# A change to a kernel

A Trainium2 kernel in raw Bass. Each change is traced through the code before it is run; then its result is given, and at the end why.

## The inputs

From the reference program:

~~~python
D_MODEL = 1024
BATCH = 1
SEQ = 256
DEPTH = 2
N_META = 16
N_MIXERS = 2
N_A_LAYERS = (DEPTH + 1) // 2
N_B_LAYERS = DEPTH // 2
DA_HEADS = 8
DA_HEAD_DIM = D_MODEL // (2 * DA_HEADS)
DA_V_DIM = 2 * DA_HEAD_DIM
Q_BLOCK = 128
SUBLN_EPS = 1e-5
RW_HEAD_DIM = 64
RW_HEADS = D_MODEL // RW_HEAD_DIM
RW_DECAY_LORA = 64
RW_AAA_LORA = 64
RW_GATE_LORA = 160
RW_N_MIX = 6
RW_LNX_EPS = 64e-5
D_FF = 2816
N_EXPERTS = 8
TOP_K = 2
D_FF_EXPERT = 3584
LN_EPS = 1e-5
DEEPNORM_ALPHA = (2.0 * DEPTH) ** 0.25
DEEPNORM_BETA = (8.0 * DEPTH) ** -0.25
N_HEADS = 8
HEAD_DIM = 128
ATTN_WIDTH = N_HEADS * HEAD_DIM
IDX_HEADS = 16
IDX_DIM = 64
TOPK_MAX = 256
D_RNN = 1408
RNN_BLOCKS = 16
RNN_BLOCK_DIM = D_RNN // RNN_BLOCKS
CONV_WIDTH = 4
LRU_C = 8.0
ROPE_THETA = 10000.0
NORM_EPS = 1e-6
SPLIT_SIZES = (ATTN_WIDTH, ATTN_WIDTH, ATTN_WIDTH, ATTN_WIDTH,
               IDX_HEADS * IDX_DIM, IDX_DIM, IDX_HEADS,
               D_RNN, D_RNN, D_MODEL, D_MODEL)
N_IN = sum(SPLIT_SIZES)
def setup_inputs(seed=0):
    out = dict(first_inputs(seed))
    for name, value in second_inputs(seed + 1).items():
        if name != "x":
            out[name + "_2"] = value
    return out
def setup_inputs(seed=0):
    import zlib
    import numpy as np
    out = dict(_drawn_inputs(seed))
    spreads = {}
    factors = {'attn_lam_q1': 3.078,
     'attn_lam_k2': 6.847,
     'attn_subln_g': 3.672,
     'rw_a0': 3.207,
     'rw_k_k': 4.384,
     'rw_lnx_g': 4.879,
     'rw_lnx_b': 3.946,
     'moe_b_router': 3.097,
     'norm_g_2': 3.511,
     'conv_b_2': 3.013,
     'b_rg_2': 8.0,
     'b_ig_2': 8.0,
     'final_g_2': 2.776}
    for name, (base, spread) in spreads.items():
        noise = np.random.default_rng([zlib.crc32(name.encode()), seed]).standard_normal(out[name].shape)
        drawn = base * np.exp(spread * noise) if base else spread * noise
        out[name] = __import__('jax').numpy.asarray(drawn.astype(out[name].dtype))
    for name, factor in factors.items():
        out[name] = (out[name] * factor).astype(out[name].dtype)
    return out
~~~

## The kernel

This version passes the check below. Parts that the changes do not touch are left out, as marked.

~~~python
import concourse.bass as bass
from concourse import mybir
from collections import Counter
import numpy as np
F32 = mybir.dt.float32
I32 = mybir.dt.int32
F32R = mybir.dt.float32r
ALU = mybir.AluOpType
ACT = mybir.ActivationFunctionType
AX = mybir.AxisListType.X
MUL, ADD, SUB, MAX = ALU.mult, ALU.add, ALU.subtract, ALU.max
D = 1024
KC = 8
NMETA = 16
SEQ = 256
T = NMETA + SEQ
ALPHA = 4.0 ** 0.25
QT = [(0, 96), (96, 96), (192, 80)]
CH = 55
NCH = 5
# ... lines 21 to 35 left out
PARAMS = [("ln_g", 32), ("ln_b", 32), ("subln", 1), ("mu", 96), ("w0", 16), ("a0", 16), ("k_k", 8), ("k_a", 8),
# ... lines 37 to 43 left out
NPAR = _o
NC_RW = TS + 9 * 56 + 8
NC_B2 = 256 + 512
O_Q, O_K, O_V, O_GA, O_IQ, O_IK, O_XR, O_GR, O_MA, O_MB = 0, 1024, 2048, 3072, 4096, 5120, 5200, 6608, 8016, 9040
SIGNALS = {event: name for name, events in {
    "ln": "ln_centred ln_var ln_sq ln_root ln_scaled",
    "attn": "lam_dots lam_exp subln subln_r subln_o subln_root at_sq attn_v scores row_max diff exps turned aq ak av v_rows",
    "attn_mm": "v_rows_mm scores_mm turned_mm attn_v_mm subln_mm subln_o_mm",
    "k_norm": "k_k k_sq k_norm k_norm_root k_norm_r k_spread",
    "k_norm_mm": "k_norm_mm k_spread_mm",
    "lora": "lora lora_h gate_h",
# ... lines 55 to 61 stand in the diff
    "route_mm": "by_expert_mm logits_mm ht_mm count_mm rank_mm rows_mm",
    "b": "iq ik iwt plus plus_exp plus_log xr xr_zero q k iw conv rot spun scored log_a roots_in lru_out rnn_in mb gr ga ma bv lru "
         "index decays roots gated squared",
    "b_mm": "rot_mm index_mm lru_mm iw_mm b_scores_mm b_turned_mm b_o_mm",
    "b_attn": "b_max b_exps b_shares b_scores b_turned b_o o_hi o_lo b_top hc_hi hc_lo rnn ma_gate",
    "b_out": "out_a out m_sum m_hi m_lo",
    "rms": "rms_sum rms_sq rms_root hn",
    "tables": "angles sines",
    "moe": "at_rows to_rows go_rows h_rows parted summed merged picks picked xe gate_row rank_row scattered mh mh_hi y_hi y_lo slots dense_in dense_out",
    "moe_mm": "merged_mm row_mm picked_mm xe_mm scattered_mm mh_mm slots_mm dense_mm dense_out_mm"}.items() for event in events.split()}
class Engine:
    def __init__(self, name, e, sem, known, counted):
        self.name, self.e, self.sem, self.known, self.counted = name, e, sem, known, counted
        self.count, self.passed, self.last, self.side = Counter(), {}, None, ""
        self.piece = Counter()
    def sig(self, event, *key, sem=None, by=1):
        s = sem or f"{SIGNALS.get(event, event)}{self.side}_{self.name}"
        self.count[s] += by
        self.last = self.counted[(event, *key)] = (s, self.count[s])
        return self.sem(s), by
    def own(self):
        return self.sig("order", self.name, self.side, self.count[f"order{self.side}_{self.name}"])
    def also(self, event, *key):
        self.counted[(event, *key)] = self.last
    def wait_ge(self, token):
        if token is None or self.passed.get(token[0], 0) >= token[1]:
            return
        self.passed[token[0]] = token[1]
        self.e.wait_ge(self.sem(token[0]), token[1])
    def at(self, event, *key):
        if not self.known:
            return None
        return self.known[(event, *key)]
class Stream:
    def __init__(self, name, slots, parts, after=None):
        self.name, self.slots, self.parts, self.after = name, slots, parts, after
        self.loads, self.pieces, self.of = [], [], {}
    def add(self, key, pairs, views=()):
# ... lines 100 to 112 left out
    def freed(self, m):
        before = m - len(self.slots)
# ... lines 115 to 118 left out
        return ("lo", self.name, pieces[-1]) if pieces else ("direct", self.name, before)
# ... lines 120 to 127 left out
def build(nc, A, out, known=None, stages=99):
# ... lines 129 to 146 left out
    PAR, CB = tile("PAR", NPAR), tile("CB", 592)
# ... lines 148 to 151 left out
    PARTS_AT = top[0]
    PARTS = [(tile(f"wh{i}", D, F32R), tile(f"wl{i}", D, F32R)) for i in range(NPART)]
    ARENA = top[0]
    PS = nc.alloc_psum_tensor("PS", [128, 8, 512], F32)
# ... lines 156 to 162 left out
    by_head = CB[:, 448:576].rearrange("p (f h) -> p f h", f=KC)
    def par(name, i=0, n=1, p=128):
        o = POFF[name] + i
        return PAR[0:p, o:o + n]
    turn, holder, bank_of = [0], {}, {}
    def bank(event, *key, b=None):
        if b is None:
            b = turn[0] % 8
            turn[0] += 1
        before, holder[b] = holder.get(b), (event, *key)
        bank_of[(event, *key)] = b
        return b, before
    def cols_view(n):
        return lambda slot: slot[:, 0:KC * n].rearrange("p (k n) -> p k n", k=KC)
    def by_cols(st, key, W, c0, n, step=128):
# ... lines 178 to 189 left out
    def projection(st, key, W, c0, n, step=128):
# ... lines 191 to 209 left out
    SA = Stream("A", RAW, PARTS, after=SQ)
# ... lines 211 to 215 left out
    unsplit(SA, "rv", A["rw_w_rkv"][0, 2], 0, D)
    low_rank(SA, "w_lora", "rw_w1", "rw_w2")
    low_rank(SA, "a_lora", "rw_a1", "rw_a2")
# ... lines 219 to 258 left out
        return pe.sig("used", st.name, n, sem=f"used_{st.name}")
    def project_unit(pe, st, event, i, m, X, Tn, x_event=None, b=None):
        n, (wh, wl) = piece(pe, st)
        b, before = bank(event, i, b=b)
        if before:
            pe.wait_ge(pe.at(*before))
        for k in range(KC):
            if x_event:
                pe.wait_ge(pe.at(*x_event, k))
# ... lines 268 to 279 stand in the diff
        for k in range(KC):
            if x_event:
                pe.wait_ge(pe.at(*x_event, k))
            for i, m, b in zip(units, ms, bs):
                c = i % 2 * 128
                t = pe.e.matmul(PS[:, b, 0:Tn], cols_view(256)(st.slot(m))[:, k, c:c + 128], X[:, k, :], start=k == 0,
                                stop=k == KC - 1)
                if k == KC - 1:
                    t.then_inc(*pe.sig("unsplit_mm", event, i))
                    pe.also(event + ".mm", i)
                    if i % 2:
                        pe.also("direct", st.name, m)
    def project_units(pe, st, event, items, X, Tn, x_event, banks=None):
        taken = []
        for j, (event, i) in enumerate(items):
            b, before = bank(event, i, b=banks[j] if banks else None)
            taken.append((event, i, b, before, *piece(pe, st)))
        for event, i, b, before, n, w in taken:
            if before:
                pe.wait_ge(pe.at(*before))
        def row(k, b, w):
            return mm3(pe.e, PS[:, b, 0:Tn], w[0][:, k, :], w[1][:, k, :], X[0][:, k, :], X[1][:, k, :], k == 0, k == KC - 1)
        for k in range(KC - 2):
            pe.wait_ge(pe.at(*x_event, k))
# ... lines 304 to 306 left out
        for event, i, b, before, n, w in taken:
            for k in range(KC - 2, KC):
                pe.wait_ge(pe.at(*x_event, k))
                t = row(k, b, w)
            t.then_inc(*used(pe, st, n))
            pe.also(event + ".mm", i)
        yield
    def contract_pe(pe, st, event, nf, X, Tn, x_event=None, banks=None, layer=None):
        def key(i):
            return i if layer is None else (layer, i)
        for half in range(2):
# ... lines 318 to 320 left out
            for g0 in range(0, nf, 2):
                n, (wh, wl) = piece(pe, st)
                g1 = min(g0 + 2, nf)
                for f in range(g0, g1):
                    if x_event:
                        pe.wait_ge(pe.at(*x_event, f))
                    for j in range(4):
# ... lines 328 to 330 left out
                        t = mm3(pe.e, PS[:, bs[j][0], 0:Tn], wh[:, f - g0, c], wl[:, f - g0, c], X[0][:, f, :],
                                X[1][:, f, :], f == 0, f == nf - 1)
                        if f == nf - 1 and j < 3:
                            t.then_inc(*pe.sig("contracted", st.name, n, j))
                            pe.also(event + ".mm", key(4 * half + j))
                t.then_inc(*used(pe, st, n))
                if g1 == nf:
                    pe.also(event + ".mm", key(4 * half + 3))
# ... lines 339 to 344 left out
        b, before = bank("busy", *key, b=at)
# ... lines 346 to 350 left out
    def norm_pe(pe, key, after, Tn=T):
        b, before = bank("ln_sum", key)
        if before:
            pe.wait_ge(pe.at(*before))
        for k in range(KC):
            pe.wait_ge(pe.at(after, k))
            t = pe.e.matmul(PS[:, b, 0:Tn], ones, H[:, k, 0:Tn], start=k == 0, stop=k == KC - 1)
        t.then_inc(*pe.sig("ln_mm", key, "sum"))
        b, before = bank("ln_var", key)
        if before:
            pe.wait_ge(pe.at(*before))
        for k in range(KC):
            pe.wait_ge(pe.at("ln_sq", key, k // 2))
            t = pe.e.matmul(PS[:, b, 0:Tn], ones, LNQ[:, k, 0:Tn], start=k == 0, stop=k == KC - 1)
        t.then_inc(*pe.sig("ln_mm", key, "var"))
        busy_pe(pe, 5, key)
    def norm_act(act, key, hi=None, st=None):
# ... lines 368 to 377 left out
        for k in range(KC):
            act.wait_ge(act.at("ln_scaled", key, k))
            if hi:
                act.e.activation(hi[:, k, :], LNQ[:, k, :], ACT.Identity, bias=par("ln_b", key * 8 + k)).then_inc(
                    *act.sig("x_hi", "ln", key, k))
            act.e.activation(H[:, k, :], LNQ[:, k, :], ACT.Identity, bias=par("ln_b", key * 8 + k)).then_inc(
                *act.sig("h", key, k))
    def norm_dve(dve, key, x=None, st=None):
# ... lines 386 to 391 left out
        dve.also("ln_sum", key)
# ... lines 393 to 397 left out
        e.reciprocal(LNR, LNS).then_inc(*dve.own())
        dve.wait_ge(dve.last)
        def low_of(k):
            dve.wait_ge(dve.at("x_hi", "ln", key, k))
            e.scalar_tensor_tensor(x[1][:, k, :], LNQ[:, k, :], par("ln_b", key * 8 + k), x[0][:, k, :].bitcast(F32), ADD,
                                   SUB).then_inc(*dve.sig("x_lo", "ln", key, k))
        for k in range(KC):
            e.scalar_tensor_tensor(LNQ[:, k, :], H[:, k, :], par("ln_g", key * 8 + k), LNR, MUL, MUL).then_inc(
# ... lines 406 to 410 left out
    def split_act(act, event, x, hi, ev=None):
# ... lines 412 to 523 left out
    def attention_act(act):
# ... lines 525 to 536 left out
        e.activation(lam[:, 0:2], lam[:, 0:2], ACT.Exp).then_inc(*act.sig("lam_exp"))
# ... lines 538 to 548 left out
        def exps(n):
            h, i = ITEMS[n]
            qn, s = QT[i][1], n % NP_
            act.wait_ge(act.at("row_max", n))
            for c in range(2):
                t = e.activation(at_e[s][0:qn, c, :], at_s[s][0:qn, c, :], ACT.Exp, bias=at_x[s][0:qn, 2 + c:3 + c],
                                 scale=0.125, accum_out=at_x[s][0:qn, 4 + c:5 + c])
            t.then_inc(*act.sig("exps", n))
# ... lines 557 to 569 left out
        for i in range(len(UNITS) + 8):
# ... lines 571 to 581 left out
            if 0 <= n < len(ITEMS):
                exps(n)
# ... lines 584 to 593 left out
    def attention_dve(dve):
# ... lines 595 to 619 left out
        def first(n):
# ... lines 621 to 625 left out
            if n >= NP_:
                dve.wait_ge(dve.at("exps", n - NP_))
# ... lines 628 to 631 left out
            dve.also("scores", n, 1)
# ... lines 633 to 636 left out
        def second(n):
# ... lines 638 to 640 left out
            dve.wait_ge(dve.at("exps", n))
# ... lines 642 to 644 left out
            e.reciprocal(x_[:, 6:8], x_[:, 4:6]).then_inc(*dve.own())
# ... lines 646 to 669 left out
        e.reciprocal(r8, n8).then_inc(*dve.own())
        dve.wait_ge(dve.last)
        e.tensor_scalar(r8, r8, 0.8, None, MUL).then_inc(*dve.sig("subln_r"))
        for h in range(8):
            dve.wait_ge(dve.at("subln_o_mm", h))
            e.scalar_tensor_tensor(at_o[:, h, :], at_o[:, h, :], par("subln"), ps("subln_o", h), MUL, MUL).then_inc(
# ... lines 676 to 740 left out
    U = [tile3(f"rw{i}", KC, TS) for i in range(14)]
    rw_r, rw_k, rw_v, rw_kk = U[0:4]
    rw_a, rw_c, rw_s = U[4:6], U[6:8], U[8:10]
    KA, BE = [U[10], U[12]], [U[11], U[13]]
    KE, RE = [rw_c[0], rw_s[1]], [rw_s[0], rw_c[1]]
    cst = tile("c_rw", NC_RW)
    gh = tile3("rw_gh", 2, T)
    n16, r16, rw_l = tile("n16", T)[0:16], tile("r16", T)[0:16], tile("rw_l", T)
    fac = [tile3(f"rw_fac{n}", KC, NCH) for n in range(2)]
# ... lines 750 to 756 left out
    MIXED = {2: of_u("mix2", 11), 3: of_u("mix3", 4), 4: of_u("mix4", 5), 5: of_u("mix5", 0)}
    for n, i in enumerate((0, 1)):
        MIXED[i] = at_offset(f"mix{i}", PARTS_AT + n * 12288, KC * T).rearrange("p (a b) -> p a b", a=KC)
    rw_l2 = at_offset("rw_l2", PARTS_AT + 27136, T)
    less_ka = at_offset("less_ka", PARTS_AT + 28224, KC)
    rw_q = at_offset("rw_q", PARTS_AT + 21024, 4 * T).rearrange("p (a b) -> p a b", a=4)
    rw_y, bonus = rw_k, rw_a[0]
    po_q, po_v = of_u("po_q", 6), of_u("po_v", 7)
    po_y = [of_u("po_yh", 8, F32R), of_u("po_yl", 9, F32R)]
    BL = 14
    CB_ = 4 * BL
    z_at = [RAW_AT]
    def scan_tile(name, cols, at=None):
# ... lines 770 to 774 left out
    def heads3(name, n, at=None):
# ... lines 776 to 782 left out
    PAD = scan_tile("sc_pad", BL * 128)
    LBC, XC, TMP = [scan_tile(f"sc_{x}", 2 * BL * BL) for x in ("lb", "xc", "tm")]
# ... lines 785 to 793 left out
    KAPPA = float(np.exp(-0.5))
# ... lines 795 to 797 left out
    def by_chunk(x):
        return x[:, :, 0:NCH * CH].rearrange("p f (c t) -> p f c t", t=CH)
# ... lines 800 to 845 left out
    def rwkv_pe(pe):
        e = pe.e
        def spread(b, f):
            for x in range(2):
                h = 2 * f + x
                t = e.matmul(PS[64 * x:64 * x + 64, b, 0:T], ident[0:16, h:h + 1].to_broadcast([16, 64]), r16, start=True,
                             stop=True)
            return t
        unsplit_units(pe, SA, "rv", range(4), MIXED[2], T, ("mixed", 2))
        for u in range(4, 8):
            unsplit_units(pe, SA, "rv", [u], MIXED[2], T)
        def lora_in(key, i):
            m = SA.of[key]
            w1v = SA.slot(m)[:, 0:D].rearrange("p (k q) -> p k q", k=KC)
            pe.wait_ge(pe.at("raw", "A", m))
            b, before = bank("lora_h", key)
            pe.wait_ge(pe.at(*before))
            for k in range(KC):
# ... lines 864 to 906 stand in the diff
            b, before = bank("k_spread", f)
            pe.wait_ge(pe.at(*before))
            spread(b, f).then_inc(*pe.sig("k_spread_mm", f))
        def half(h):
            return 64 * (h % 2), h // 2
        def take(event, *key, b=None):
            b, before = bank(event, *key, b=b)
            pe.wait_ge(pe.at(*before))
            return b
        def first(g):
            d, ci = groups[g]
            t = slice(ci * CH, ci * CH + CB_)
            a_, b_ = (BE[0], KE[0]) if d == 0 else (KE[1], BE[1])
            pe.wait_ge(pe.at("prep", d, "be"))
            pe.wait_ge(pe.at("prep", d, "ke"))
# ... lines 922 to 937 left out
        def back(w):
# ... lines 939 to 944 left out
            for i in range(BL):
                x = e.transpose(PS[:, 4 + i // 4, i % 4 * 128:i % 4 * 128 + n], PAD[0:n, i * 128:(i + 1) * 128], ident[0:n, 0:n])
# ... lines 947 to 979 left out
        def pre(g):
            d, ci = groups[g]
            t = slice(ci * CH, ci * CH + CB_)
            pe.wait_ge(pe.at("prep", d, "ka"))
            pe.wait_ge(pe.at("prep", d, "re"))
            for nm, a_, b_ in (("akp", KA, KE), ("arp", KA, RE), ("abq", BE, RE)):
# ... lines 986 to 991 left out
            for nm, src in (("kt", KA[d]), ("bt", BE[d]), ("vt", rw_v)):
# ... lines 993 to 1000 left out
        def res(g):
            d, ci = groups[g]
            t = slice(ci * CH, ci * CH + CB_)
# ... lines 1004 to 1007 left out
            for h in range(16):
                p, f = half(h)
                o = PS[p:p + CB_, b, f * 64:(f + 1) * 64]
                e.matmul(o, AKP[g % 2][p:p + CH, f, :], VT[ci][p:p + CH, f, :], start=True, stop=False)
# ... lines 1012 to 1022 left out
        def out(g):
            d, ci = groups[g]
            t = slice(ci * CH, ci * CH + CH)
# ... lines 1026 to 1028 left out
            for h in range(16):
                p, f = half(h)
                o, q_ = PS[p:p + 64, b, f * 64:f * 64 + CH], slice(p, p + CH)
                e.matmul(o, sm[d][p:p + 64, f, :], RE[d][p:p + 64, f, t], start=True, stop=False)
                e.matmul(o, VT[ci][q_, f, :], ARP[g % 2][q_, f, 0:CH], start=False, stop=False)
                x = e.matmul(o, RU[g % 2][q_, f, :], ABQ[g % 2][q_, f, 0:CH], start=False, stop=True)
            x.then_inc(*pe.sig("scan_mm", "y", g))
        def grow(g):
# ... lines 1037 to 1039 left out
            for h in range(16):
                p, f = half(h)
                o, q_ = PS[p:p + 64, b, f * 64:(f + 1) * 64], slice(p, p + CH)
# ... lines 1043 to 1045 left out
        for u in range(8):
            unsplit_units(pe, SA, "r", [u], MIXED[0], T, ("mixed", 0))
# ... lines 1048 to 1053 left out
        pe.wait_ge(pe.at("bonus"))
        for c in range(4):
            for f in (2 * c, 2 * c + 1):
                take("bonus_v", c, b=f)
                t = e.matmul(PS[:, f, 0:T], blk, bonus[:, f, 0:T], start=True, stop=True)
# ... lines 1059 to 1066 left out
        for f in range(KC):
            pe.wait_ge(pe.at("y_sq", f // 2))
            t = e.matmul(PS[0:16, b, 0:T], by_head[:, f, :], po_q[:, f, :], start=f == 0, stop=f == KC - 1)
# ... lines 1070 to 1084 left out
        for f in range(KC + 2):
# ... lines 1086 to 1091 left out
            if f + 2 == KC:
                pe.also("direct", "A", m)
# ... lines 1094 to 1096 left out
    def rwkv_act(act):
# ... lines 1098 to 1100 left out
            e.activation(dst[:, u, 0:T], ps(what, u), ACT.Copy).then_inc(*act.sig(what, u))
        for u in range(8):
            evacuated("rv", rw_v, u)
        for key, func, x in (("w_lora", ACT.Tanh, rw_l), ("a_lora", ACT.Copy, rw_l2)):
            act.wait_ge(act.at("lora_mm", key))
            e.activation(x, ps("lora_h", key), func).then_inc(*act.sig("lora_h", key))
        def lora(key, dst, bias):
            for f in range(KC):
                for n in range(2):
# ... lines 1110 to 1123 stand in the diff
            if f >= 4:
                act.wait_ge(act.at("k_norm_mm", f - 4))
            e.activation(rw_q[:, f % 4, :], rw_kk[:, f, 0:T], ACT.Square).then_inc(*act.sig("k_sq", f))
# ... lines 1127 to 1142 stand in the diff
        for u in range(8):
            evacuated("r", rw_r, u)
        def solve(w, part):
            if part < 2:
                return
            act.wait_ge(act.at("solved", w))
            if w:
                act.wait_ge(act.at("scan_mm", "back", w - 1))
            for k in range(4):
                o = PAD.rearrange("p (i h r) -> p i h r", i=BL, h=2)[:, :, :, k * BL:(k + 1) * BL]
                for h in range(2):
                    i = XC.rearrange("p (h r i) -> p h i r", h=2, r=BL)
                    x = e.activation(o[:, :, h, :], i[:, h], ACT.Copy, scale=of_block(k))
# ... lines 1156 to 1165 left out
        def pre(g):
            d, ci = groups[g]
            for nm, dst, sc_ in (("kt", KT[g % 2], 1.0), ("bt", BT[g % 2], -1.0), ("vt", VT[ci], 1.0)):
# ... lines 1169 to 1171 left out
                if nm == "vt" and g == 1:
                    act.wait_ge(act.at("bonus.kd"))
                if nm == "vt" and g in (2, 3, 4):
                    act.wait_ge(act.at("bonus"))
                e.activation(dst, ps64(nm, g), ACT.Copy, scale=sc_).then_inc(*act.sig(nm, g))
# ... lines 1177 to 1195 left out
        e.activation(n16, n16, ACT.Sqrt).then_inc(*act.sig("y_var_root"))
# ... lines 1197 to 1206 left out
    def of_block(k, sign=0):
        o = TS + 9 * CB_ + 4 * sign + k
# ... lines 1209 to 1217 left out
    def rwkv_dve(dve):
        e = dve.e
        def mix(i, k):
            X = MIXED[i][:, k, :]
            e.scalar_tensor_tensor(X, rw_e[:, k, 1:T + 1], par("mu", 48 + i * 8 + k), H[:, k, :], MUL, SUB).then_inc(*dve.own())
            dve.wait_ge(dve.last)
            e.scalar_tensor_tensor(X, rw_e[:, k, 0:T], par("mu", i * 8 + k), X, MUL, SUB).then_inc(*dve.sig("mixed", i, k))
# ... lines 1225 to 1228 left out
            e.tensor_scalar(rw_e[:, r, 0:1], H[:, r, 0:1], -1.0, None, MUL)
            e.tensor_copy(rw_e[:, r, T:T + 1], H[:, r, T - 1:T]).then_inc(*dve.own())
            dve.wait_ge(dve.last)
            mix(2, k)
            mix(2, k + 1)
        for x in (rw_r, rw_k, rw_v, rw_kk, *rw_a, *rw_c):
            e.memset(x[:, :, T:TS], 0.0)
        e.tensor_scalar(less_ka, par("k_a", 0, 8), -1.0, 1.0, MUL, ADD).then_inc(*dve.sig("less_ka"))
        for i in (3, 4, 1, 5, 0):
# ... lines 1238 to 1250 stand in the diff
        def half_k(d, f):
            r = slice(f, f + 4)
            dve.wait_ge(dve.at("k_part", d, f + 3))
            dve.wait_ge(dve.at("k", f + 3))
            e.tensor_tensor(rw_a[d][:, r], rw_a[d][:, r], rw_k[:, r], MUL).then_inc(*dve.sig("prep", d, "kd"))
            dve.wait_ge(dve.last)
# ... lines 1257 to 1276 stand in the diff
        dve.wait_ge(dve.last)
        for h in range(2):
            o = h * BL * BL
            x = e.memset(XC[:, o:o + BL * BL:BL + 1], 1.0)
        x.then_inc(*dve.sig("scan_zero"))
        for f in range(KC):
            dve.wait_ge(dve.at("k_spread_mm", f))
            e.tensor_tensor(rw_kk[:, f, 0:T], rw_kk[:, f, 0:T], ps("k_spread", f), MUL).then_inc(*dve.sig("k_spread", f))
        dve.wait_ge(dve.last)
        for d in range(2):
# ... lines 1287 to 1294 stand in the diff
            for d in range(2):
                dve.wait_ge(dve.at("exp", d, "re"))
                e.tensor_tensor(RE[d][:, r], RE[d][:, r], rw_r[:, r], MUL).then_inc(*dve.sig("prep", d, "re"))
        received(0, 4)
        def first(g):
            dve.wait_ge(dve.at("scan_mm", "first", g))
            if g >= 8:
                dve.wait_ge(dve.at("scan_mm", "upd", g - 8))
            e.tensor_tensor(NX[g % 8], ps56("first", g), mask("upper"), MUL).then_inc(*dve.sig("first", g))
        def forward(w):
# ... lines 1305 to 1314 left out
            for b in range(4):
                dve.also("forward.bank", w, b)
        def solve(w, part):
            xc = XC.rearrange("p (h i j) -> p h i j", h=2, i=BL)
# ... lines 1319 to 1329 left out
        def level(g, l, part):
# ... lines 1331 to 1335 left out
            elif l:
# ... lines 1337 to 1340 left out
                dve.also(nm, g, 1)
# ... lines 1342 to 1345 left out
        def pre(g):
            d, ci = groups[g]
            for nm, dst, mk in (("akp", AKP, f"strict{d}"), ("arp", ARP, f"incl{d}"), ("abq", ABQ, f"neg{d}")):
                dve.wait_ge(dve.at("scan_mm", nm, g))
                if g == 1:
                    dve.wait_ge(dve.at("bonus.kd"))
# ... lines 1352 to 1354 left out
        def out(g):
            d, ci = groups[g]
            yv, src = rw_y[:, :, ci * CH:ci * CH + CH], ps64("y", g)[:, :, 0:CH]
# ... lines 1358 to 1363 left out
        def grow(g):
# ... lines 1365 to 1368 left out
            e.tensor_tensor(sm[d], sm[d], bc(fac[d][:, :, ci if d == 0 else ci - 1], [128, KC, 64], 2), MUL).then_inc(
# ... lines 1370 to 1391 left out
        e.tensor_scalar(n16, ps("y_var", p=16), 1.0 / 64, 64e-5, MUL, ADD).then_inc(*dve.sig("y_var"))
        low(dve, SA)
        dve.wait_ge(dve.at("y_var_root"))
        e.reciprocal(r16, n16).then_inc(*dve.sig("y_var_r"))
# ... lines 1396 to 1398 left out
        for f in range(KC):
            dve.wait_ge(dve.at("y_norm_mm", f))
            e.scalar_tensor_tensor(y[:, f, :], y[:, f, :], par("lnx_g", f), ps("y_norm", f), MUL, MUL).then_inc(
                *dve.sig("y_norm", f))
            dve.wait_ge(dve.last)
            e.scalar_tensor_tensor(y[:, f, :], y[:, f, :], par("lnx_b", f), po_v[:, f, :], ADD, ADD).then_inc(*dve.own())
# ... lines 1405 to 1407 left out
            dve.also("y_out", f)
# ... lines 1409 to 1415 left out
    def rwkv_pool(pool):
        e = pool.e
        pool.wait_ge(pool.at("prep", 1, "re"))
        pool.wait_ge(pool.at("r", 7))
        e.tensor_tensor(bonus, rw_a[0], rw_a[1], ADD).then_inc(*pool.sig("bonus.kd"))
        pool.wait_ge(pool.last)
        e.tensor_tensor(bonus, bonus, rw_r, MUL).then_inc(*pool.own())
        pool.wait_ge(pool.last)
        e.tensor_tensor(bonus, bonus, bc(par("r_k", 0, 8), [128, KC, TS], 2), MUL).then_inc(*pool.sig("bonus"))
# ... lines 1425 to 1481 left out
    def load_moe(sp):
# ... lines 1483 to 1485 left out
        elif m == len(EARLY):
            sp.wait_ge(sp.at("direct", "A", SA.of["router"]))
# ... lines 1488 to 1500 left out
        seen, before = dict(x.passed), {s: x.count[s] for s in shared}
# ... lines 1502 to 1512 left out
        b, before = bank(what, pe.side, e_)
# ... lines 1514 to 1518 left out
    def moe_pe(pe):
# ... lines 1520 to 1523 left out
        b, before = bank("by_expert")
# ... lines 1525 to 1529 left out
        pe.also("direct", "A", m)
# ... lines 1531 to 1544 left out
        b, before = bank("count")
# ... lines 1546 to 1574 left out
    def dense_pe(pe):
# ... lines 1576 to 1578 left out
        for e_ in range(NE):
            for g, j in ((g, j) for g in range(NG) for j in range(2)):
# ... lines 1581 to 1591 left out
                pe.also("dense_mm", e_, 4 * g + 3, j)
            for half in range(2):
# ... lines 1594 to 1605 left out
                for j in range(4):
                    pe.also("dense_out_mm", e_, 4 * half + j)
# ... lines 1608 to 1649 left out
    def sparse_pe(pe):
# ... lines 1651 to 1704 left out
        for e_ in range(NE):
            xh, xl = xe[e_ % 2]
            for g in range(NG):
                for what in ("gate", "up"):
# ... lines 1709 to 1716 left out
                    pe.also(what + ".mm", "s", e_, g)
                    if what == "gate" and g:
                        turned(e_, g - 1)
            for hf in range(2):
# ... lines 1721 to 1734 left out
                pe.also("y_moe.mm", e_, hf)
        scatter(NE - 1)
    def sparse_act(act):
# ... lines 1738 to 1761 left out
        def row(e_, hf):
# ... lines 1763 to 1776 left out
            e.activation(Yh[0:CAP, c], ps("y_moe", e_, hf, p=CAP, n=512), ACT.Copy, scale=gs[0:CAP, 0:1]).then_inc(
# ... lines 1778 to 1782 left out
        def parted(i):
# ... lines 1784 to 1786 left out
            e.activation(YR[0][0:qn, i, :], YR[0][0:qn, i, :], ACT.Copy, scale=rt_[i][0:qn, 34:35]).then_inc(
# ... lines 1788 to 1821 left out
    def sparse_dve(dve):
# ... lines 1823 to 1836 left out
        def gathered(e_):
            xh, xl = xe[e_ % 2]
            for hf in range(2):
# ... lines 1840 to 1843 left out
                dve.also("xe", e_, hf)
        def row(e_, hf):
# ... lines 1846 to 1849 left out
            dve.also("y_moe", e_, hf)
        def scatter(e_):
            for f in range(KC):
# ... lines 1853 to 1856 left out
                dve.also("scattered", e_, f)
# ... lines 1858 to 1905 left out
    def route_rows(dve):
        e = dve.e
        X = [(i, rt_[i][0:qn], sc[i][0:qn], qn) for i, (q0, qn) in enumerate(QT)]
        ab = [x[:, 32:34] for i, x, s, qn in X]
        for i, x, s, qn in X:
# ... lines 1911 to 1913 left out
        for i, x, s, qn in X:
# ... lines 1915 to 1917 left out
        for i, x, s, qn in X:
# ... lines 1919 to 1922 left out
        for i, x, s, qn in X:
# ... lines 1924 to 1926 left out
        for i, x, s, qn in X:
# ... lines 1928 to 1934 left out
        for i, x, s, qn in X:
# ... lines 1936 to 1941 left out
        for i, x, s, qn in X:
# ... lines 1943 to 1967 left out
    def moe_act(act):
        e = act.e
        for i, (q0, qn) in enumerate(QT):
            x = sc[i][0:qn]
            act.wait_ge(act.at("top_logit", i))
            e.activation(x[:, 24:32], x[:, 0:8], ACT.Exp, bias=x[:, 16:17], accum_out=x[:, 17:18]).then_inc(*act.sig("odds", i))
# ... lines 1974 to 1983 left out
        norm_act(act, 3, st=SB if stages > 4 else None)
    def moe_dve(dve):
        e = dve.e
        X = [sc[i][0:qn] for i, (q0, qn) in enumerate(QT)]
        b = bank_of["logits",]
        own = [None] * 3
# ... lines 1990 to 1995 left out
        for i, x in enumerate(X):
            e.tensor_tensor(x[:, 0:8], PS[0:QT[i][1], b, i * NE:(i + 1) * NE], par("b_router", 0, 8, QT[i][1]), ADD).then_inc(
                *dve.sig("logits"))
            own[i] = dve.last
        for i, x in enumerate(X):
# ... lines 2001 to 2003 left out
        for i, x in enumerate(X):
            dve.wait_ge(own[i])
            e.tensor_scalar(x[:, 16:17], x[:, 8:9], -1.0, None, MUL).then_inc(*dve.sig("top_logit", i))
        for i, x in enumerate(X):
            dve.wait_ge(dve.at("odds", i))
            e.reciprocal(x[:, 18:19], x[:, 17:18]).then_inc(*dve.own())
            own[i] = dve.last
        for i, x in enumerate(X):
# ... lines 2012 to 2014 left out
        for i, x in enumerate(X):
# ... lines 2016 to 2018 left out
        for i, x in enumerate(X):
# ... lines 2020 to 2024 left out
        for i, x in enumerate(X):
# ... lines 2026 to 2028 left out
        for i, x in enumerate(X):
# ... lines 2030 to 2032 left out
        for i, x in enumerate(X):
            e.reciprocal(x[:, 20:21], x[:, 19:20]).then_inc(*dve.own())
            own[i] = dve.last
        for i, x in enumerate(X):
# ... lines 2037 to 2040 left out
        for i, x in enumerate(X):
# ... lines 2042 to 2066 left out
        norm_dve(dve, 3, st=SB if stages > 4 else None)
# ... lines 2068 to 2089 left out
    score, bias = tile3("b_score", 2, SEQ), tile3("b_bias", 2, SEQ)
# ... lines 2091 to 2193 left out
        b, before = bank("rms_sum", l)
# ... lines 2195 to 2210 left out
    def rms_dve(dve, l, O, gain, gi):
# ... lines 2212 to 2215 left out
        e.reciprocal(rr1, rr2).then_inc(*dve.own())
        dve.wait_ge(dve.last)
        for k in range(KC):
            e.scalar_tensor_tensor(O[:, k, :], X2[:, k, :], par(gain, gi + k), rr1, MUL, MUL).then_inc(*dve.sig("hn", l, k))
# ... lines 2220 to 2226 left out
    def projected(pe, l, what, i, X=None, x_event=None, m=128, b=None):
        project_unit(pe, SB, what, (l, i), m, X or (hh, hl), SEQ, x_event, b)
    def psb(what, l, i, p=128):
        return ps(what, (l, i), p=p, n=SEQ)
    def second_pe(pe, l):
# ... lines 2232 to 2247 left out
        pe.also("ik.mm", l)
        b, before = bank("iw", l)
# ... lines 2250 to 2287 left out
        for x in range(2):
            m = SB.of["gates", l, x]
            pe.wait_ge(pe.at("raw", "B", m))
            for n in range(NRB):
# ... lines 2292 to 2296 left out
                if n == NRB - 1:
                    pe.also("direct", "B", m)
# ... lines 2299 to 2301 left out
        for u in range(4):
# ... lines 2303 to 2313 left out
            pe.also("bv.mm", l, u)
# ... lines 2315 to 2371 left out
    def second_act(act, l):
# ... lines 2373 to 2385 left out
        e.activation(rel[0][0:16, :], ps("iwt", l, p=16, n=SEQ), ACT.Copy, scale=1.0 / 32).then_inc(*act.sig("iwt", l))
        e0, ab, u1, mk_, ln = [spv[:, i, :] for i in range(5)]
        act.wait_ge(act.at("plus", l, 0))
        e.activation(e0, ab, ACT.Exp).then_inc(*act.sig("plus_exp", l))
# ... lines 2390 to 2415 left out
        for x, (dst, bn) in enumerate(((RR_, "b_rg"), (II_, "b_ig"))):
            for n in range(NRB):
                act.wait_ge(act.at("lru_mm", l, x, n))
                e.activation(dst[:, n, :], ps("lru", l, x, n, p=RB, n=SEQ), ACT.Sigmoid, bias=par(bn, l * NRB + n, 1, RB)).then_inc(
# ... lines 2420 to 2426 left out
        def decays(n):
            c = slice(2 * n, 2 * n + 2)
            act.wait_ge(act.at("log_a", l, n))
            e.activation(AA_[:, c, :], RR_[:, c, :], ACT.Exp).then_inc(*act.own())
            act.wait_ge(act.last)
            e.activation(RR_[:, c, :], RR_[:, c, :], ACT.Tanh, scale=-1.0).then_inc(*act.sig("decays", l, n))
        for u in range(4):
            for half in range(2):
                high(act, SB)
                if u or half:
                    decays(2 * u + half - 1)
# ... lines 2438 to 2441 left out
        decays(7)
# ... lines 2443 to 2465 left out
        e.activation(zeros[:, 0:1], ones[:, 0:1], ACT.Exp).then_inc(*act.own())
        def exps(n):
            h, i = ITEMS2[n]
            nk = 128 * (i + 1)
            x = b_x[n % 4]
            act.wait_ge(act.at("b_max", l, n))
            if n >= 4:
                act.wait_ge(act.at("b_turned_mm", l, n - 4))
            e.activation(b_e[n % 4][:, 0:nk], b_s[n % 4][:, 0:nk], ACT.Exp, bias=x[:, 1:2], scale=SC, accum_out=x[:, 2:3]).then_inc(
                *act.sig("b_exps", l, n))
# ... lines 2476 to 2490 left out
        for n in range(len(ITEMS2) + 4):
            if n < len(ITEMS2):
                exps(n)
# ... lines 2494 to 2516 left out
    def second_dve(dve, l):
# ... lines 2518 to 2526 left out
        lamp = par("lam", l * NRB, NRB, RB)
# ... lines 2528 to 2542 left out
        e.reciprocal(u1, u1).then_inc(*dve.own())
# ... lines 2544 to 2552 left out
        def conv(n):
            o = C1[:, n, :]
            dve.wait_ge(dve.at("xr", (l, n)))
            for i in range(4):
                w = par("conv_w", (l * 4 + i) * NRC + n)
                if i == 0:
                    e.tensor_scalar(o, XR[:, n, 0:SEQ], w, par("conv_b", l * NRC + n), MUL, ADD).then_inc(*dve.own())
# ... lines 2560 to 2630 left out
        def top_bias(i):
# ... lines 2632 to 2635 left out
            e.scalar_tensor_tensor(bias[:, i, 0:128 * (i + 1)], o, NEG, ca, ADD, ADD).then_inc(*dve.sig("b_top", l))
        def root_in(n):
            c = slice(2 * n, 2 * n + 2)
            dve.wait_ge(dve.at("decays", l, n))
# ... lines 2640 to 2677 left out
        for u in range(KC):
# ... lines 2679 to 2683 left out
            else:
# ... lines 2685 to 2688 left out
                for f in range(c.start + 1, c.stop):
                    dve.also("rnn_in", l, f)
        def first(n):
# ... lines 2692 to 2698 left out
            e.tensor_tensor(s_, ps("b_scores", l, n, n=nk), bias[:, i, 0:nk], ADD).then_inc(*dve.sig("b_scores", l, n))
# ... lines 2700 to 2703 left out
        def second(n):
# ... lines 2705 to 2707 left out
            e.reciprocal(x_[:, 3:4], x_[:, 2:3]).then_inc(*dve.own())
# ... lines 2709 to 2722 left out
        def hc_low(f):
# ... lines 2724 to 2726 left out
            if f + 1 < 11:
                dve.also("hc_lo", l, f + 1)
# ... lines 2729 to 2787 left out
    def sync(sp):
# ... lines 2789 to 2795 left out
        e.dma_start(PAR, A["par"]).then_inc(*sp.sig("consts", by=16))
# ... lines 2797 to 2810 left out
        while sp.piece["A"] < SA.of["rv", 0] + NRAW:
# ... lines 2812 to 2890 left out
def constants():
# ... lines 2892 to 2905 left out
    rw[:, 0:TS] = (np.arange(TS) % CH != 0)
    i, t = np.arange(64)[:, None], np.arange(56)[None, :]
    there = (i < CH) & (t < CH)
# ... lines 2909 to 2911 left out
    at = (np.arange(128)[:, None] % 4 == np.arange(4)[None, :]).astype(f)
# ... lines 2913 to 2940 left out
def lay_out(inputs):
    g = {k: np.asarray(v) for k, v in inputs.items()}
    par = np.zeros((128, NPAR), np.float32)
    def put(name, m):
        o = POFF[name]
        par[0:m.shape[0], o:o + m.shape[1]] = m
    for name, src in (("ln_g", "ln_g"), ("ln_b", "ln_b"), ("subln", "attn_subln_g"), ("mu", "rw_mu"), ("w0", "rw_w0"),
                      ("a0", "rw_a0"), ("k_k", "rw_k_k"), ("k_a", "rw_k_a"), ("r_k", "rw_r_k"),
# ... lines 2949 to 2959 left out
    arrays = {"par": par, "hT": np.ascontiguousarray(hT)}
# ... lines 2961 to 2975 left out
        A = {n: nc.dram_tensor(f"in_{n}", a.shape, mybir.dt.from_np(a.dtype), kind="ExternalInput").ap()
             for n, a in arrays.items()}
# ... lines 2978 to 2983 left out
~~~

## The check

Each version is built for the chip and then run in the instruction-level simulator with its race detector on. The run must end, and the outputs must be finite and agree with the reference within bounds. A version can fail by a data race, a semaphore race, a deadlock, NaN or inf, wrong values, a read of memory that it has not written, or a refusal by the build. The simulator fills memory that was never written with NaN and refuses most reads of bytes that still belong to an earlier tile.

## Change 1, to the kernel above

~~~diff
--- before.py
+++ after.py
@@ -55,7 +55,7 @@
     "lora_mm": "lora_mm gate_h_mm",
     "scan": "first forwarded solved padded xu xl level.w level.xu level.xl inverse akp arp abq kt bt vt res upd y grown "
             "state scan_zero",
-    "rw_out": "rv k r decays exp prep rate_taken k_part less_ka bonus bonus.kd",
+    "rw_out": "rv k r decays exp fac prep rate_taken k_part less_ka bonus bonus.kd",
     "y_out": "y_mean y_sq y_var y_var_root y_var_r bonus_v y_norm y_gate",
     "y_out_mm": "y_mean_mm bonus_mm y_var_mm y_norm_mm",
     "route": "by_expert logits top_logit odds mk count flag ht ht_hi rank rows",
@@ -268,12 +268,12 @@
             t = mm3(pe.e, PS[0:m, b, 0:Tn], wh[:, k, :], wl[:, k, :], X[0][:, k, :], X[1][:, k, :], k == 0, k == KC - 1)
         t.then_inc(*used(pe, st, n))
         pe.also(event + ".mm", i)
-    def unsplit_units(pe, st, event, units, X, Tn, x_event=None):
+    def unsplit_units(pe, st, event, units, X, Tn, x_event=None, at=None):
         ms = [st.of[event, i // 2 * 256] for i in units]
         bs = []
         for i, m in zip(units, ms):
             pe.wait_ge(pe.at("raw", st.name, m))
-            b, before = bank(event, i)
+            b, before = bank(event, i, b=at)
             if before:
                 pe.wait_ge(pe.at(*before))
             bs.append(b)
@@ -864,43 +864,49 @@
                 pe.wait_ge(pe.at("mixed", i, k))
                 t = e.matmul(PS[:, b, 0:T], w1v[:, k, :], MIXED[i][:, k, :], start=k == 0, stop=k == KC - 1)
             t.then_inc(*pe.sig("lora_mm", key))
-        def lora_out(key, x):
+        def lora_out(key, x, f):
             m = SA.of[key]
             w2v = SA.slot(m)[:, D:2 * D]
             pe.wait_ge(pe.at("lora_h", key))
-            for f in range(KC):
-                for n in range(2):
-                    b, before = bank("lora", key, f, n)
-                    pe.wait_ge(pe.at(*before))
-                    t = e.matmul(PS[:, b, 0:T], w2v[64 * n:64 * n + 64, f * 128:(f + 1) * 128], x[64 * n:64 * n + 64, :],
-                                 start=True, stop=True)
-                    t.then_inc(*pe.sig("lora_mm", key, f, n))
-            pe.also("direct", "A", m)
+            for n in range(2):
+                b, before = bank("lora", key, f, n, b=4 + (2 * f + n) % 4)
+                pe.wait_ge(pe.at(*before))
+                t = e.matmul(PS[:, b, 0:T], w2v[64 * n:64 * n + 64, f * 128:(f + 1) * 128], x[64 * n:64 * n + 64, :],
+                             start=True, stop=True)
+                t.then_inc(*pe.sig("lora_mm", key, f, n))
+            if f == KC - 1:
+                pe.also("direct", "A", m)
+        def k_unit(u):
+            unsplit_units(pe, SA, "k", [u], MIXED[1], T, ("mixed", 1), at=u % 4)
         lora_in("w_lora", 3)
         lora_in("a_lora", 4)
-        lora_out("w_lora", rw_l)
-        lora_out("a_lora", rw_l2)
-        for u in range(KC + 2):
-            if u == 2:
-                b, before = bank("k_norm")
-                pe.wait_ge(pe.at(*before))
-            if u < KC:
-                unsplit_units(pe, SA, "k", [u], MIXED[1], T, ("mixed", 1))
-            if u >= 2:
-                f = u - 2
-                pe.wait_ge(pe.at("k_sq", f))
-                e.matmul(PS[0:16, b, 0:T], by_head[:, f, :], rw_q[:, f % 4, :], start=f == 0, stop=f == KC - 1).then_inc(
-                    *pe.sig("k_norm_mm", f))
+        for x, (key, y) in enumerate((("w_lora", rw_l), ("a_lora", rw_l2))):
+            for f in range(KC):
+                lora_out(key, y, f)
+                if f in (1, 5):
+                    k_unit(2 * x + f // 4)
+        k_bank, before = bank("k_norm", b=4)
+        pe.wait_ge(pe.at(*before))
+        def head_sum(f):
+            pe.wait_ge(pe.at("k_sq", f))
+            e.matmul(PS[0:16, k_bank, 0:T], by_head[:, f, :], rw_q[:, f % 4, :], start=f == 0, stop=f == KC - 1).then_inc(
+                *pe.sig("k_norm_mm", f))
+        for u in range(4, KC):
+            k_unit(u)
+            head_sum(u - 4)
         m = SA.of["g1"]
         gv = cols_view(160)(SA.slot(m))
         pe.wait_ge(pe.at("raw", "A", m))
         for j, w in enumerate([128, 32]):
-            b, before = bank("gate_h", j)
+            b, before = bank("gate_h", j, b=5 + j)
             pe.wait_ge(pe.at(*before))
             for k in range(KC):
                 pe.wait_ge(pe.at("mixed", 5, k))
                 t = e.matmul(PS[0:w, b, 0:T], gv[:, k, j * 128:j * 128 + w], MIXED[5][:, k, :], start=k == 0, stop=k == KC - 1)
             t.then_inc(*pe.sig("gate_h_mm", j))
+            if j == 0:
+                for f in range(4, KC):
+                    head_sum(f)
         pe.also("direct", "A", m)
         pe.wait_ge(pe.at("k_norm_r"))
         for f in range(KC):
@@ -1110,14 +1116,21 @@
                     act.wait_ge(act.at("lora_mm", key, f, n))
                     e.activation(dst[n][:, f, 0:T], ps("lora", key, f, n), ACT.Sigmoid, bias=par(bias, n * 8 + f)).then_inc(
                         *act.sig("lora", key, f, n))
-        def exps(d):
+        def rate_exps(d):
             act.wait_ge(act.at("decays", d))
             sign = -KAPPA if d == 0 else KAPPA
             e.activation(KA[d], (rw_s if d == 0 else rw_c)[d], ACT.Exp, scale=-sign).then_inc(*act.sig("exp", d, "ka"))
-            e.activation(fac[d], by_chunk(rw_s[d])[:, :, :, CH - 1], ACT.Exp, scale=-KAPPA).then_inc(*act.own())
-            act.wait_ge(act.last)
+            e.activation(fac[d], by_chunk(rw_s[d])[:, :, :, CH - 1], ACT.Exp, scale=-KAPPA).then_inc(*act.sig("fac", d))
+        def exps(d):
+            sign = -KAPPA if d == 0 else KAPPA
+            act.wait_ge(act.at("fac", d))
             e.activation(KE[d], KE[d], ACT.Exp, scale=sign).then_inc(*act.sig("exp", d, "ke"))
             e.activation(RE[d], RE[d], ACT.Exp, scale=sign).then_inc(*act.sig("exp", d, "re"))
+        def k_part(d):
+            act.wait_ge(act.at("rate_taken", d))
+            for f in range(KC):
+                e.activation(rw_a[d][:, f, 0:T], rw_a[d][:, f, 0:T], ACT.Identity, bias=less_ka[:, f:f + 1],
+                             scale=par("k_a", f)).then_inc(*act.sig("k_part", d, f))
         def k_square(f):
             act.wait_ge(act.at("k_k", f))
             evacuated("k", rw_k, f)
@@ -1127,16 +1140,20 @@
         lora("w_lora", rw_c, "w0")
         lora("a_lora", rw_a, "a0")
         act.wait_ge(act.at("less_ka"))
-        for d in range(2):
-            exps(d)
-            for f in range(4 * d, 4 * d + 4):
-                k_square(f)
-            act.wait_ge(act.at("rate_taken", d))
-            for f in range(KC):
-                e.activation(rw_a[d][:, f, 0:T], rw_a[d][:, f, 0:T], ACT.Identity, bias=less_ka[:, f:f + 1],
-                             scale=par("k_a", f)).then_inc(*act.sig("k_part", d, f))
+        k_square(0)
+        k_square(1)
+        rate_exps(0)
+        exps(0)
+        k_square(2)
+        k_square(3)
+        rate_exps(1)
+        k_part(0)
+        for f in range(4, KC):
+            k_square(f)
+        k_part(1)
         act.wait_ge(act.at("k_norm"))
         e.activation(n16, n16, ACT.Sqrt).then_inc(*act.sig("k_norm_root"))
+        exps(1)
         for j, w in enumerate([128, 32]):
             act.wait_ge(act.at("gate_h_mm", j))
             e.activation(gh[0:w, j, :], ps("gate_h", j, p=w), ACT.Sigmoid).then_inc(*act.sig("gate_h", j))
@@ -1238,13 +1255,19 @@
             for k in range(KC):
                 mix(i, k)
         def decays(d):
-            dve.wait_ge(dve.at("lora", "w_lora", 7, 1))
             dve.wait_ge(dve.at("c_rw"))
-            dve.wait_ge(dve.last)
             for f in range(KC):
+                dve.wait_ge(dve.at("lora", "w_lora", f, d))
                 e.tensor_tensor_scan(rw_s[d][:, f, :], cst[:, 0:TS], rw_c[d][:, f, :], 0.0, MUL, ADD).then_inc(*dve.own())
-            dve.wait_ge(dve.last)
+            done = dve.last
+            for f in (2 * d, 2 * d + 1):
+                kk(f)
+            dve.wait_ge(done)
             e.tensor_tensor(rw_c[d], rw_s[d], rw_c[d], SUB).then_inc(*dve.sig("decays", d))
+        def rate(d):
+            dve.wait_ge(dve.at("lora", "a_lora", 7, 1))
+            dve.wait_ge(dve.at("exp", d, "ka"))
+            e.tensor_tensor(BE[d], KA[d], rw_a[d], MUL).then_inc(*dve.sig("rate_taken", d))
         def kk(f):
             dve.wait_ge(dve.at("k.mm", f))
             e.tensor_scalar(rw_kk[:, f, 0:T], ps("k", f), par("k_k", f), None, MUL).then_inc(*dve.sig("k_k", f))
@@ -1257,20 +1280,22 @@
             e.tensor_tensor(KA[d][:, r], KA[d][:, r], rw_a[d][:, r], MUL).then_inc(*dve.sig("prep", d, "ka"))
         decays(0)
         decays(1)
-        for d in range(2):
-            for f in range(4 * d, 4 * d + 4):
-                kk(f)
-            dve.wait_ge(dve.at("lora", "a_lora", 7, 1))
-            dve.wait_ge(dve.at("exp", d, "ka"))
-            e.tensor_tensor(BE[d], KA[d], rw_a[d], MUL).then_inc(*dve.sig("rate_taken", d))
-        for d in range(2):
-            half_k(d, 0)
+        rate(0)
+        kk(4)
+        kk(5)
+        rate(1)
+        half_k(0, 0)
+        kk(6)
+        kk(7)
+        half_k(0, 4)
         dve.wait_ge(dve.at("k_norm_mm", KC - 1))
         e.tensor_scalar(n16, ps("k_norm", p=16), 1e-24, None, MAX).then_inc(*dve.sig("k_norm"))
+        e.memset(PAD, 0.0).then_inc(*dve.own())
         dve.wait_ge(dve.at("k_norm_root"))
         e.reciprocal(r16, n16).then_inc(*dve.sig("k_norm_r"))
-        for x in (PAD, XC):
-            e.memset(x, 0.0).then_inc(*dve.own())
+        half_k(1, 0)
+        half_k(1, 4)
+        e.memset(XC, 0.0).then_inc(*dve.own())
         e.memset(flat(sm[0]), 0.0)
         e.memset(flat(sm[1]), 0.0).then_inc(*dve.sig("state", 0))
         dve.also("state", 1)
@@ -1287,8 +1312,6 @@
             e.tensor_tensor(BE[d], BE[d], rw_kk, MUL).then_inc(*dve.sig("prep", d, "be"))
             dve.wait_ge(dve.at("exp", d, "ke"))
             e.tensor_tensor(KE[d], KE[d], rw_kk, MUL).then_inc(*dve.sig("prep", d, "ke"))
-        for d in range(2):
-            half_k(d, 4)
         def received(f, n):
             r = slice(f, f + n)
             dve.wait_ge(dve.at("r", f + n - 1))
~~~

### Trace

1. Hunks in order.
 - SIGNALS: `fac` joins the `rw_out` group, so no new semaphore name.
 - `unsplit_units`: gains `at`, passed as `b` to `bank`.
 - PE: `lora_out` does one f, in banks 4..7. k units go to banks 0..3, `k_norm` to 4, `gate_h` to 5 and 6. Head sums 4..7 move behind gate_h 0.
 - ACT: `exps` is split into `rate_exps` and `exps`, and `k_part` becomes a function. The order changes, with `exps(1)` after the root.
 - DVE `decays`: waits per f, contains two `kk` calls, and drops two `wait_ge(dve.last)`. `rate` is new.
 - DVE order: the `half_k(d, 4)` calls move forward, the PAD memset moves before the `k_norm_root` wait, and XC is zeroed later. The late `half_k(d, 4)` loop is gone.

2. PSUM, lora. `b=4 + (2 * f + n) % 4` gives f=0: 4,5; f=1: 6,7; f=2: 4,5; f=7: 6,7. Each call waits `pe.at(*before)`. For f=2, n=0 that is ("lora", key, 0, 0), which ACT signals after its read. If an old holder is an rv unit or `lora_h`, ACT signals it before its first lora read. No bank is overwritten while being read.

3. PSUM, k. Units 0..3 take banks 0..3 and units 4..7 take them again. Unit 4 waits ("k", 0). DVE reads that bank too, in `kk`. Could PE overwrite under DVE? `k_square` begins `act.wait_ge(act.at("k_k", f))` and only then evacuates, so ("k", 0) follows both readers. ACT and DVE reads of the bank are ordered by the same line.

4. Banks 4, 5, 6. `k_norm` waits for (a_lora, 6, 0), since 12 % 4 = 0. gate_h 0 waits for (a_lora, 6, 1) and gate_h 1 for (a_lora, 7, 0). The k_norm sum stays open while gate_h 0 starts its own. The Trainium skill's PSUM page says a first matmul clears the written bits of its own 2 KiB bank only, so bank 5's start leaves bank 4's sum alone. f=0 starts and f=7 stops, in rising order: 0..3 in the unit loop, 4..7 after gate_h 0. The gate's `t.then_inc` comes before those head sums, so its increment sits on its own matmul.

5. Raw slots. k_unit(0) and k_unit(1) now run while `w_lora` is held. If the k pieces follow `a_lora` directly, call the pieces W, W+1, W+2, W+3. Piece W+2 is read while W is held, and W+3 while W+1 is held. Three slots suffice for both: W+2 replaces W-1 (rv, finished), and W+3 replaces W, freed at f = 7. NRAW and the order of adds are left out. Two slots would block, but that cannot be established here.

6. Deadlock walk.
 - DVE `decays(0)` needs lora w (f, 0), then k.mm 0 and 1. PE issues those after w f=1 and f=5, needing from DVE only mixes already made.
 - `decays(1)` needs k.mm 2 and 3, issued after a_lora f=1 and f=5. ACT drains lora a without needing DVE.
 - PE unit 4 waits ("k", 0). ACT k_square(0) needs k_k 0 from inside `decays(0)`. Closed.
 - ACT: squares 0,1, `rate_exps(0)` (decays 0), `exps(0)`, squares 2,3 (kk 2,3 in `decays(1)`), `rate_exps(1)`, `k_part(0)` (rate 0 needs exp 0 ka, already issued).

7. Second half of the walk.
 - PE unit 4 then head_sum(0) through unit 7 then head_sum(3) need k 0..3 and k_sq 0..3, all ahead of `k_part(0)` on ACT.
 - DVE kk 4,5, then `rate(1)` needs exp 1 ka (issued). `half_k(0, 0)` needs k_part (0, 3) and k 3. kk 6,7 follow.
 - ACT squares 4..7 need k_k 4..7 and k_norm_mm 0..3. `half_k(0, 4)` needs k 7, whose k_k 7 is just ahead of it on DVE.
 - k_norm_mm 7 needs k_sq 7 and g1. DVE signals `k_norm`, ACT roots, and DVE takes the reciprocal.
 - `half_k(1, ...)` needs k_part 1, before the root on ACT. gate_h on ACT follows `exps(1)`, and its matmuls precede PE's wait on `k_norm_r`. No cycle appears.

8. Removed waits in `decays`. The pads of rw_c are zeroed by a memset without an increment. Does the scan still see them? Every later `mix` runs `dve.wait_ge(dve.last)` on an instruction issued after the memset, 40 times over. The Trainium skill's PSUM page calls the VectorE queue strict FIFO, and these waits are on real completions of later engine instructions. The ACT rows are covered by `dve.at("lora", "w_lora", f, d)`, with d as the plane written. For d=1 the tokens are at or below one already passed, or are waited for.

9. The same removal leaves the last mix and the first scan without a wait between them. The mix writes MIXED[0] in the parts area; the scan writes U[8]. A clash would need `rw_e` to lie under U[8], whose placement is left out. It would be a write after a read on one engine, with no wait between them. No failure follows from the printed lines.

10. The subtraction still waits `done`, the eighth scan. kk writes only rw_kk, so placing it between is harmless. The wait token was saved before `kk` moved `dve.last`.

11. `exps`. KE[1] is rw_s[1], which `fac[1]` reads; `act.at("fac", d)` orders the overwrite. KA[1] reads rw_c[1], overwritten as RE[1] later still; fac follows ka on the same in-order engine, so the wait covers it. DVE's use of fac in `grow` comes after its waits for exp ke and re, issued behind fac. `rate` waits exp ka and lora a (7, 1), and `k_part` waits `rate_taken` before changing rw_a.

12. `half_k` moves before `k_spread`. It touches rw_a, rw_k and KA, not BE or rw_kk. BE was made from KA by `rate(d)` earlier in both orders, so KA is changed only after its use. The last `prep d ka` and `kd` tokens come from `half_k(d, 4)`, the full set. Pool's wait on ("prep", 1, "re") is later on DVE and covers rw_a.

13. PAD earlier. It is allocated by `scan_tile`, in the region that starts at RAW_AT. The old wait on the root carried PE only through k_norm_mm 7. The new memset has that same wait, and it now covers gate_h 0 too. The dropped ACT ordering concerns k_part 1, whose operands are U tiles, less_ka and PAR; less_ka sits at PARTS_AT + 28224. XC and sm are still zeroed after the root, and the `wait_ge(dve.last)` behind `state` covers XC before its ones.

14. Bank turn. 16 + 16 + 1 + 8 + 2 = 43 turn steps vanish, rotating later banks by 3. k_spread sweeps all eight banks with `before` waits. k_spread on bank 5 waits gate_h 0, which ACT signals independently of it. Later phases are partly unseen but use the same holder table.

15. Weighing: no certain fault. The riskiest access is unit 4's rewrite of bank 0, read by both DVE and ACT; it is closed by `act.wait_ge(act.at("k_k", f))` before the evacuation, plus `pe.at(*before)`. What remains is the unseen NRAW, the placement of `rw_e` and the later bank rotation. The forecast is that the version passes.

Verdict before the run: it passes the check (chance of passing: 83 in 100).

### Result

The version passed the check. It also gave the right result on a Trainium2 chip.

## Why change 1 passed

A near version failed with a data race:

~~~text
RaceCondition: Single-core race (core 0)
WRITE(sc_xc_167) without proper synchronization with prior op READ(less_ka_141) which is Activation instruction #403, but this WRITE is only synchronized with Activation instructions through #402.
Prior Instruction I-32398 : ACT Activation wait:S[rw_out_dve]>=3 out=[dt.float32@rw5_113_set:[[2208, 128], [1, 272]]] in=[dt.float32@rw5_113_set:[[2208, 128], [1, 272]], dt.float32@less_ka_141_set:[[8, 128], [1, 1]], dt.float32@PAR_49_set+201:[[727, 128], [1, 1]], 0] func=ActivationFunctionType.Identity  update:S[rw_out_act]++1
[cut]
~~~

From that version to this one:

~~~diff
--- before.py
+++ after.py
@@ -1291,6 +1291,10 @@
         dve.wait_ge(dve.at("k_norm_mm", KC - 1))
         e.tensor_scalar(n16, ps("k_norm", p=16), 1e-24, None, MAX).then_inc(*dve.sig("k_norm"))
-        for x in (PAD, XC):
-            e.memset(x, 0.0).then_inc(*dve.own())
+        e.memset(PAD, 0.0).then_inc(*dve.own())
+        dve.wait_ge(dve.at("k_norm_root"))
+        e.reciprocal(r16, n16).then_inc(*dve.sig("k_norm_r"))
+        half_k(1, 0)
+        half_k(1, 4)
+        e.memset(XC, 0.0).then_inc(*dve.own())
         e.memset(flat(sm[0]), 0.0)
         e.memset(flat(sm[1]), 0.0).then_inc(*dve.sig("state", 0))
@@ -1301,8 +1305,4 @@
             x = e.memset(XC[:, o:o + BL * BL:BL + 1], 1.0)
         x.then_inc(*dve.sig("scan_zero"))
-        dve.wait_ge(dve.at("k_norm_root"))
-        e.reciprocal(r16, n16).then_inc(*dve.sig("k_norm_r"))
-        half_k(1, 0)
-        half_k(1, 4)
         for f in range(KC):
             dve.wait_ge(dve.at("k_spread_mm", f))
~~~

The easiest place to break is the zeroing of `XC`. The message reports the write to `sc_xc` against an earlier read of `less_ka`, so their bytes overlap; the full scan-tile layout is left out.

`less_ka` is read as bias throughout `k_part(1)`, now one of ACT's last jobs before the root. Two things on DVE keep `e.memset(XC, 0.0)` behind those reads. `dve.wait_ge(dve.at("k_norm_root"))` waits on an ACT instruction issued after `k_part(1)`. `half_k(1, 4)` waits for ("k_part", 1, 7), the last of the eight reads.

The near version zeroed `PAD` and `XC` after the wait on `k_norm_mm` and the `n16` clamp, before both waits. That wait reaches ACT only through `k_sq` 7, likely the #402 of the message. The named read, #403, takes `rw5` with no offset and waits `rw_out_dve` >= 3. The count is `less_ka` 1, `rate_taken` 2 and 3, so it is `k_part(1)` at f = 0. The lines that differ move only the `XC` writes (its zeroing and its ones) and the state zeroing behind the root and `half_k(1, 4)`; `PAD` stays early in both.

The deciding rule comes from the message: a write needs a wait that reaches the earlier read on the other engine.

The trace in hindsight. Step 13 decided it, but only in part. It saw that the early `PAD` memset loses its order against `k_part(1)`, placed `less_ka` at "PARTS_AT + 28224", and noted that "XC and sm are still zeroed after the root". It never joined the two: `XC` shares bytes with `less_ka`. It did not name the ("k_part", 1, 7) wait inside `half_k(1, 4)` either.

Step 15 ranked bank 0 as riskiest and so passed over this place. 

Steps 5, 9, 13 and 14 rested partly on left-out lines. The pass settles for the checker the slot count, the placement of `rw_e`, the early `PAD` memset and the rotated banks. The chip run gave the right result.

To carry over. When a memset of a reused region is moved earlier past a wait on another engine, list that engine's last reads of every small tile in the region, per-partition bias columns included, and check that a remaining wait reaches the last one.
